# A change to a kernel

A Trainium2 kernel in Tile. Each change is traced through the code before it is run; then its result is given, and at the end why.

## The inputs

From the reference program:

~~~python
D_MODEL = 1024
BATCH = 1
SEQ = 2048
DEPTH = 1
CHUNK = 64
N_MIXERS = 2
CONV_WIDTH = 3
N_HEADS = 16
HEAD_DIM = D_MODEL // N_HEADS
LEFT_CHUNKS = 8
BAND = (LEFT_CHUNKS + 1) * CHUNK
MAX_REL_DIST = 256
N_REL = 2 * MAX_REL_DIST + 1
D_FF = (((8 * D_MODEL + 2) // 3 + 255) // 256) * 256
N_CONV_LAYERS = (DEPTH + N_MIXERS - 1) // N_MIXERS
N_ATTN_LAYERS = DEPTH // N_MIXERS
N_ADA = 6
RMS_EPS = 1e-6
NEG_INF = -1e30
kernel_name = "hybrid_conv_chunkattn_sandwich_adaln"
_drawn_inputs = setup_inputs
def setup_inputs(seed: int = 0) -> dict:
    key = jax.random.key(seed)
    ks = jax.random.split(key, 14)
    f32 = jnp.float32
    sd = D_MODEL ** -0.5
    x = jax.random.normal(ks[0], (BATCH, SEQ, D_MODEL), f32)
    c = jax.random.normal(ks[1], (BATCH, D_MODEL), f32)
    ada_w = jax.random.normal(ks[2], (DEPTH, D_MODEL, N_ADA * D_MODEL), f32) * (0.5 * sd)
    ada_b = jax.random.normal(ks[3], (DEPTH, N_ADA * D_MODEL), f32) * 0.02
    norm_gains = 1.0 + 0.02 * jax.random.normal(ks[4], (DEPTH, 4, D_MODEL), f32)
    conv_w_in = jax.random.normal(ks[5], (N_CONV_LAYERS, D_MODEL, 3 * D_MODEL), f32) * sd
    conv_w = jax.random.normal(ks[6], (N_CONV_LAYERS, CONV_WIDTH, D_MODEL), f32) * (CONV_WIDTH ** -0.5)
    conv_w_out = jax.random.normal(ks[7], (N_CONV_LAYERS, D_MODEL, D_MODEL), f32) * sd
    attn_w_qkv = jax.random.normal(ks[8], (N_ATTN_LAYERS, D_MODEL, 3 * D_MODEL), f32) * sd
    attn_rel_bias = jax.random.normal(ks[9], (N_ATTN_LAYERS, N_HEADS, N_REL), f32) * 0.1
    attn_w_out = jax.random.normal(ks[10], (N_ATTN_LAYERS, D_MODEL, D_MODEL), f32) * sd
    ffn_w_gate_up = jax.random.normal(ks[11], (DEPTH, D_MODEL, 2 * D_FF), f32) * sd
    ffn_w_down = jax.random.normal(ks[12], (DEPTH, D_FF, D_MODEL), f32) * (D_FF ** -0.5)
    return {"x": x, "c": c, "ada_w": ada_w, "ada_b": ada_b, "norm_gains": norm_gains,
            "conv_w_in": conv_w_in, "conv_w": conv_w, "conv_w_out": conv_w_out,
            "attn_w_qkv": attn_w_qkv, "attn_rel_bias": attn_rel_bias, "attn_w_out": attn_w_out,
            "ffn_w_gate_up": ffn_w_gate_up, "ffn_w_down": ffn_w_down}
def setup_inputs(seed=0):
    import zlib
    import numpy as np
    out = dict(_drawn_inputs(seed))
    spreads = {}
    factors = {'norm_gains': 3.769}
    for name, (base, spread) in spreads.items():
        noise = np.random.default_rng([zlib.crc32(name.encode()), seed]).standard_normal(out[name].shape)
        drawn = base * np.exp(spread * noise) if base else spread * noise
        out[name] = __import__('jax').numpy.asarray(drawn.astype(out[name].dtype))
    for name, factor in factors.items():
        out[name] = (out[name] * factor).astype(out[name].dtype)
    return out
~~~

## The kernel

This version passes the check below. Parts that the changes do not touch are left out, as marked.

~~~python
from contextlib import ExitStack
from functools import partial
import numpy as np
import concourse.bass as bass
import concourse.tile as tile
from concourse import mybir
from concourse._compat import with_exitstack
F32 = mybir.dt.float32
F32R = mybir.dt.float32r
AF = mybir.ActivationFunctionType
ALU = mybir.AluOpType
P = 128
D = 1024
T = 2048
FF = 2816
KD = D // P
NF = FF // P
FH = NF // 2
EPS = 1e-6
CH = 512
NU = 2
SUBS = ((0, 4), (4, 4), (8, 3))
# ... lines 23 to 31 stand in the diff
@with_exitstack
def hybrid_conv_layer(
    ctx: ExitStack,
    tc: tile.TileContext,
    x: bass.AP,
# ... lines 37 to 43 stand in the diff
    w_out: bass.AP,
    w_gu: bass.AP,
    w_down: bass.AP,
    out: bass.AP,
):
    nc = tc.nc
    class Engine:
        def __init__(self, engine):
# ... lines 52 to 57 left out
    V, A, PE, G, SP = map(Engine, (nc.vector, nc.scalar, nc.tensor, nc.gpsimd, nc.sync))
    const = ctx.enter_context(tc.tile_pool(name="const", bufs=1))
    bigs, pairs, raws, sb = (ctx.enter_context(tc.tile_pool(name=n, bufs=1)) for n in ("bigs", "pairs", "raws", "sb"))
    dram = ctx.enter_context(tc.tile_pool(name="dram", bufs=1, space=bass.MemoryType.DRAM))
    ps = ctx.enter_context(tc.tile_pool(name="ps", bufs=1, space=bass.MemoryType.PSUM))
    def big(name, dt=F32):
        return bigs.tile([P, 4, CH], dt, tag="big", bufs=NBIG, name=name)
    def raw(name):
        return raws.tile([P, CH], F32, tag="raw", bufs=NRAW, name=name)
    def pair(name):
        return pairs.tile([P, 2, CH], F32, tag="wp", bufs=NWP, name=name)
    def tmp(name):
        return sb.tile([P, CH + 2], F32, tag="tmp", bufs=NTMP, name=name)
    def small(n, name):
        return sb.tile([P, n], F32, tag="small", bufs=16, name=name)
    def bank(name):
        return ps.tile([P, CH], F32, tag="mm", bufs=8, name=name)
    now = [0]
    waiting = []
    def later(slots, f):
        waiting.append((now[0] + slots, len(waiting), f))
    def run(gen):
        def step():
            n = next(gen, None)
# ... lines 82 to 89 left out
            for w in sorted(ready, key=lambda w: w[:2]):
                waiting.remove(w)
                w[2]()
    def spare_bank():
        s = slots[min(int(now[0]), len(slots) - 1)]
        return s.ph.kind in ("in", "gu") or s.op not in ("P1", "P2")
    vt = const.tile([P, 112 + 24], F32, name="vt")[:, :112]
    A.dma_start(vt, vec)
# ... lines 98 to 104 stand in the diff
    mean = const.tile([P, 1], F32, name="mean")
    V.memset(mean, 1.0 / D)
    mhalf = const.tile([P, 4], F32, name="mhalf")
# ... lines 108 to 124 stand in the diff
            half = slice(h * CH, (h + 1) * CH)
            row = raw(f"c{ms[0]}_{h}")
            SP.dma_start(row, c_row[:, half].to_broadcast((P, CH)))
            todo = [(m, n) for m in ms for n in range(KD)]
            tiles = {}
            def load(i, half=half, todo=todo, tiles=tiles):
# ... lines 131 to 137 stand in the diff
            yield pace
            A.activation(row, row, AF.Silu)
            load(2)
            yield pace
            for i, (m, n) in enumerate(todo):
                load(i + 3)
                t = tiles.pop(i)
                V.tensor_tensor_reduce(t, t, row, 1.0, 0.0, ALU.mult, ALU.add, col(s2[m, h], n))
                yield pace
        for m in ms:
            i, which = m // 3, m % 3
            t = small(KD, f"mf{m}")
            V.tensor_tensor(t, s2[m, 0], s2[m, 1], ALU.add)
            b = vt[:, VB + m * KD : VB + (m + 1) * KD]
            if which == 0:
                V.tensor_tensor(mB[i], t, b, ALU.add)
            else:
                V.tensor_tensor(t, t, b, ALU.add)
                g = VG + (2 * i + which - 1) * KD
                if which == 1:
                    V.scalar_tensor_tensor(mA[i], t, 1.0, vt[:, g : g + KD], ALU.add, ALU.mult)
                else:
                    V.tensor_tensor(mG[i], t, vt[:, g : g + KD], ALU.mult)
            yield 1
    def root(v, name):
        q = sb.tile([P, 4], F32, tag="q", bufs=8, name=name + "q")
        G.tensor_tensor(q, v, mhalf, ALU.pow)
        yield 1
        return q
    def at_once(gen):
        while True:
            try:
                next(gen)
            except StopIteration as e:
                return e.value
    def diagonal(q, name):
        dg = tmp(name + "d")
        for t in range(4):
            V.tensor_scalar(dg[:, t * P : (t + 1) * P], ident, q[:, t : t + 1], None, ALU.mult)
        return dg
    def spread(dg, name):
        ps_ = bank(name + "b")
        PE.matmul(ps_, one, dg[:, :CH], start=True, stop=True)
        rb = sb.tile([P, CH], F32, tag="rb", bufs=NRB, name=name + "r")
        A.copy(rb, ps_)
        return rb
    def spread_later(q, name, put, lag=4):
        dg = diagonal(q, name)
        yield lag
        put(spread(dg, name))
    def keep_row(q, name):
        row = scratch([CH], name + "w")
        later(8, lambda: A.dma_start(row.rearrange("(p t) -> p t", t=4), q))
        return row
    def repeat_later(row, name, put):
        rb = sb.tile([P, CH], F32, tag="rb", bufs=NRB, name=name + "r")
        SP.dma_start(rb, row.rearrange("(a n) -> a n", a=1).to_broadcast((P, CH)))
        yield 8
        put(rb)
    def norm_of_sums(acc, name):
        st = bank(name + "s")
        for t in range(4):
            PE.matmul(st[:, t : t + 1], acc[:, t * P : (t + 1) * P], mean, start=True, stop=True)
        v = small(4, name + "v")
        V.tensor_scalar(v, st[:, :4], EPS, None, ALU.add)
        yield 1
        return (yield from root(v, name))
    def norm_of_rows(g, name, put):
        s = [small(4, f"{name}a{i}") for i in range(2)]
        rows = [(t, i) for t in range(4) for i in range(2)]
        xr = {}
        def load(k):
            if k < len(rows):
                t, i = rows[k]
                xr[k] = raw(f"xr{g}{t}{i}")
                r0 = g * CH + t * P
                SP.dma_start(xr[k], x[r0 : r0 + P, i * CH : (i + 1) * CH])
        load(0)
        yield 2
        for k, (t, i) in enumerate(rows):
            load(k + 1)
            yield 2
            A.activation(xr[k], xr[k], AF.Square, scale=1.0 / 32.0, accum_out=s[i][:, t : t + 1])
        yield 1
        v = small(4, name + "v")
        V.tensor_tensor(v, s[0], s[1], ALU.add)
        V.tensor_scalar(v, v, EPS, None, ALU.add)
        yield 1
        q = yield from root(v, name)
# ... lines 227 to 230 left out
    ops = ("A11", "A12", "A22", "S1", "S2", "S3", "S4")
    y_d = [{o: scratch([P, 4, CH], f"y{u}{o}") for o in ops} for u in range(NU)]
    act_d = [{o: scratch([P, FH, CH], f"act{u}{o}") for o in ops} for u in range(NU)]
    z_d = [[scratch([P, KD, CH], f"z{u}{c}") for c in range(2)] for u in range(NU)]
    x1_d = [[scratch([P, KD, CH], f"x1{u}{c}") for c in range(2)] for u in range(NU)]
    z2_d = [[scratch([P, KD, CH], f"z2{u}{c}") for c in range(2)] for u in range(NU)]
    weights = {"in": w_in, "out": w_out, "gu": w_gu, "down": w_down}
    kept = {}
    def width(kind, grp):
        return P * (SUBS[grp // 4][1] if kind == "down" else 4)
    def load_block(kind, grp, b):
        n = width(kind, grp)
        t = raw(f"{kind}{grp}b{b}")
        SP.dma_start(t[:, :n], weights[kind][grp, b][:, :n])
        return t[:, :n]
    class Blocks:
        NEEDS = {"P1": ("11",), "P2": ("21",), "P7": ("12", "22"), "P6": ("12", "22", "11+")}
        AFTER = {"P5": ("P2", "P6")}
        FROM = {"11": 0, "12": 1, "22": 2, "21": 3, "11+": 0}
        def __init__(self, kind, grp):
            self.kind, self.grp, self.b, self.split, self.summed = kind, grp, {}, {}, set()
        def load(self, op):
            for i in self.NEEDS.get(op, ()):
                if i not in self.b:
                    self.b[i] = load_block(self.kind, self.grp, self.FROM[i])
        def sum(self, op):
# ... lines 257 to 263 stand in the diff
                V.tensor_tensor(b["21"], b["21"], b["11+"], ALU.subtract)
                V.tensor_tensor(b["11+"], b["22"], b["11+"], ALU.subtract)
        def operand(self, op):
            return self.b[{"P1": "11", "P2": "21", "P3": "22", "P4": "21", "P5": "11+", "P6": "11+", "P7": "12"}[op]]
    class Between(Blocks):
        TURN = ("P1", "P3", "P5", "P2", "P7", "P6", "P4")
        NEEDS = {"P1": ("11",), "P3": ("22",), "P5": ("12",), "P2": ("21",)}
        AFTER = {"P5": ("P1",), "P6": ("P5",), "P4": ("P2",)}
        def sum(self, op):
            b = self.b
            if op == "P5":
                V.tensor_tensor(b["11"], b["12"], b["11"], ALU.subtract)
            elif op == "P7":
                V.tensor_tensor(b["12"], b["22"], b["12"], ALU.subtract)
            elif op == "P6":
                V.tensor_tensor(b["11"], b["22"], b["11"], ALU.subtract)
            elif op == "P4":
                V.tensor_tensor(b["21"], b["21"], b["11"], ALU.subtract)
        def operand(self, op):
            return self.b[{"P1": "11", "P3": "22", "P5": "11", "P2": "21", "P7": "12", "P6": "11", "P4": "21"}[op]]
    class Single:
        AFTER = {}
        def __init__(self, kind, grp, cols):
            self.kind, self.grp, self.cols = kind, grp, cols
        def load(self, op):
            self.t = raw(f"{self.kind}{self.grp}{op}")[:, : self.cols.stop - self.cols.start]
            if op in ("P1", "P2", "P3"):
                src = weights[self.kind][self.grp, {"P1": 0, "P2": 3, "P3": 2}[op]]
            else:
                src = kept[self.kind, self.grp, op]
            SP.dma_start(self.t, src[:, self.cols])
# ... lines 295 to 298 left out
    def sums_later(kind, grps, pace):
        for grp in grps:
            n = width(kind, grp)
            def done(op, t, grp=grp, n=n):
                kept[kind, grp, op] = scratch([P, CH], f"k{kind}{grp}{op}")
                later(3, lambda: A.dma_start(kept[kind, grp, op][:, :n], t))
            b11, b12 = (load_block(kind, grp, b) for b in (0, 1))
            yield pace
            b22 = load_block(kind, grp, 2)
            yield pace
            G.tensor_tensor(b11, b12, b11, ALU.subtract)
            done("P5", b11)
            b21 = load_block(kind, grp, 3)
            yield pace
            G.tensor_tensor(b12, b22, b12, ALU.subtract)
            done("P7", b12)
            yield pace
            G.tensor_tensor(b22, b22, b11, ALU.subtract)
            done("P6", b22)
            yield pace
            G.tensor_tensor(b21, b21, b22, ALU.subtract)
            done("P4", b21)
            yield pace
    class Weight:
        def __init__(self, kind, grp, op, of, keep=False, ks=None, whole_words=False):
            self.whole_words = whole_words
            self.kind, self.grp, self.op, self.of, self.keep = kind, grp, op, of, keep
            self.key = (kind, grp, op)
            self.n = width(kind, grp)
            if ks:
                self.n = len(ks) * P
                self.of = Single(kind, grp, slice(ks[0] * P, (ks[-1] + 1) * P))
            elif of:
                of.split[op] = self
        def whole(self):
            if self.of is None:
                self.w = pair(f"{self.kind}{self.grp}{self.op}k")
                SP.dma_start(self.w[:, :, : self.n], kept[self.key][:, :, : self.n])
        def blocks(self):
            if self.of:
                self.of.load(self.op)
        def sums(self):
            if self.of:
                for op in self.of.AFTER.get(self.op, ()):
                    advance("low", self.of.split[op].place)
                self.of.sum(self.op)
        def high(self):
            if self.of:
                self.t = self.of.operand(self.op)
                if self.whole_words:
                    return
                self.w = pair(f"{self.kind}{self.grp}{self.op}")
                A.copy(self.w[:, 0, : self.n].bitcast(F32R), self.t)
# ... lines 352 to 358 stand in the diff
                    later(lag, lambda: E.dma_start(kept[self.key][:, :, :n], w[:, :, :n]))
    class Phase:
        def __init__(self, kind, u):
            self.kind, self.u, self.name = kind, u, f"{kind}{u}"
            self.A = {}
            if kind == "in":
                turn = ((0,), (1,), (2,), (3,)) if u == 0 else ((1,), (0, 2), (3,))
# ... lines 366 to 371 left out
    class Slot:
        def __init__(self, ph, n, op, sub=0):
            self.ph, self.n, self.op, self.sub = ph, n, op, sub
            self.g = ph.state[n]
            self.key, self.ks, subs = 0, range(4), 1
            if ph.kind == "down":
                self.key, self.ks, subs = sub, range(SUBS[sub][1]), len(SUBS)
            elif ph.kind == "out" and op in ("P1", "P2"):
                self.ks, subs = (range(3), range(3, 4))[sub], 2
            self.first, self.last = sub == 0, sub == subs - 1
            if ph.kind == "in":
                self.grp = 3 * self.g.i + "cCb".index(self.g.what)
            else:
                self.grp = sub * 4 + n if ph.kind == "down" else n
# ... lines 386 to 408 left out
    class Group:
        def __init__(self, ph, n, what, i):
            self.ph, self.n, self.what, self.i = ph, n, what, i
            self.name = f"{ph.name}{what}{i}"
            self.done = set()
        def dst(self, c):
# ... lines 415 to 419 left out
            if c == "22" and self.ph.name == "in0":
                return raw(f"{self.name}_{c}")
            t = tmp(f"{self.name}_{c}")
            setattr(self, "t" + c, t)
            return t[:, 2:]
        def act(self, tok):
            k, pos = self.i % FH, 2 * (self.i // FH)
            if k not in self.ph.y:
                self.ph.y[k] = big(f"{self.ph.name}a{k}")
            return self.ph.y[k][:, pos + tok, :]
        def after(self, op):
            if op == "P1":
                self.c11 = self.dst("11")
                A.copy(self.c11, self.pa)
            elif op == "P2":
                V.tensor_tensor(self.c11, self.pb, self.c11, ALU.add)
                self.ready("11")
            elif op == "P6":
                self.c21 = self.dst("21")
                A.copy(self.c21, self.pa)
            elif op == "P5":
                self.c22 = self.dst("22")
                A.copy(self.c22, self.pa)
# ... lines 443 to 454 left out
        def ready_c(self, c, lower=0):
# ... lines 456 to 543 left out
    def add_square(acc, key, z, name, E=G, lag=1, in_turn=True):
# ... lines 545 to 549 left out
        if key not in acc:
            acc[key] = tmp(name)
            square(acc[key])
        else:
            sq = tmp(name)
# ... lines 555 to 560 left out
    def sums(t, d, k, name, own=None):
        s1, s2, s4 = (tmp(f"{name}{i}")[:, :CH] for i in (1, 2, 4))
# ... lines 563 to 585 left out
    def high(t, kn, name):
        hi = big(name + "h", F32R)
        A.copy(hi[:, :kn, :], t[:, :kn, :])
        return hi
    def low(t, hi, kn, name=None):
        lo = big(name + "l", F32R) if name else t.bitcast(F32R)
# ... lines 592 to 597 left out
    class Features:
# ... lines 599 to 601 left out
        def load(self, *keys):
            for key in keys:
                self.t[key] = big(f"{self.ph.name}{key}")
                self.src(self.t[key], *self.place[key])
        def scale(self, key, k4s=range(4)):
            tok, kk = self.place[key]
            for k4 in k4s:
                scaled(self.t[key], self.i, kk, self.rb[tok], k4)
        def shift(self, key, k4s=range(4)):
            for k4 in k4s:
                shifted(self.t[key], self.i, self.place[key][1], k4)
        def s1(self):
            V.tensor_tensor(self.t["c"], self.t["c"], self.t["d"], ALU.add)
        def s4(self):
            V.tensor_tensor(self.t["b"], self.t["b"], self.t["a"], ALU.subtract)
        SOURCE = {"A11": "a", "A12": "b", "S3": "e", "S2": "a", "S1": "c", "S4": "b", "A22": "d"}
        def high(self, op):
            self.hi[op] = high(self.t[self.SOURCE[op]], 4, self.ph.name + op)
        def low(self, op):
            self.ph.A[op, 0] = low(self.t[self.SOURCE[op]], self.hi[op], 4, self.ph.name + op)
        def upper(self, op, shift=False, less=None):
            t, name = self.t[self.SOURCE[op]], self.ph.name + op
            A_ = self.ph.A[op, 0] = big(name + "h", F32R), big(name + "l", F32R)
            for k4 in range(4):
                if shift:
                    self.shift(self.SOURCE[op], (k4,))
                if less:
                    a, b = (self.t[x] for x in less)
                    V.tensor_tensor(t[:, k4, :], a[:, k4, :], b[:, k4, :], ALU.subtract)
                A.copy(A_[0][:, k4, :], t[:, k4, :])
# ... lines 632 to 634 left out
        def lower(self, op, k4s):
            t, (hi, lo) = self.t[self.SOURCE[op]], self.ph.A[op, 0]
            for k4 in k4s:
                V.tensor_tensor(lo[:, k4, :], t[:, k4, :], hi[:, k4, :].bitcast(F32), ALU.subtract)
# ... lines 639 to 657 left out
    def loaded(ph, slots, first):
        d = (y_d if ph.kind == "out" else act_d)[ph.u]
        tiles = {}
        for n, s in enumerate(slots):
            if s.n == 0:
# ... lines 663 to 668 left out
                def load(op=op, k0=k0, k=k, t=tiles[op, s.key], name=name):
                    if not t:
                        t[0] = big(name)
                    SP.dma_start(t[0][:, k, :], d[op][:, k0 + k.start : k0 + k.stop, :])
                def upper(k=k, t=tiles[op, s.key], name=name):
                    if len(t) < 2:
                        t[1] = big(name + "h", F32R)
                    A.copy(t[1][:, k, :], t[0][:, k, :])
                def lower(op=op, key=s.key, k=k, t=tiles[op, s.key]):
                    lo = t[0].bitcast(F32R)
                    V.tensor_tensor(lo[:, k, :], t[0][:, k, :], t[1][:, k, :].bitcast(F32), ALU.subtract)
                    ph.A[op, key] = t[1], lo
                if ph.kind == "out" and op in ("A11", "A12", "S1", "S2"):
                    if s.sub == 0:
# ... lines 683 to 688 left out
                        def lower_of(src, last=last):
                            hi, lo = last()
# ... lines 691 to 704 left out
    slots, first, own = [], {}, {}
    for ph in phases:
        ph.last = ph is phases[-1]
        own[ph.name] = s = resident(ph) if ph.kind in ("in", "gu") else lockstep(ph)
        ph.y, ph.parts, ph.acc, ph.tiles_done = {}, {}, {}, [0, 0]
# ... lines 710 to 718 left out
    order, of = [], {}
# ... lines 720 to 727 left out
        ph = s.ph
        if ph.kind in ("out", "down"):
# ... lines 730 to 747 left out
        w.place = i
    steps = {"whole": [0, WHOLE], "blocks": [0, BLOCKS], "low": [0, LOW], "high": [0, HIGH], "sums": [0, SUMS]}
    BEFORE = {"low": "high", "high": "sums", "sums": "blocks"}
    def advance(step, to):
        st = steps[step]
        while st[0] <= to:
            if step in BEFORE:
                advance(BEFORE[step], st[0])
            getattr(order[st[0]], step)()
            st[0] += 1
    def supply(i):
        for step, (_, ahead) in steps.items():
# ... lines 760 to 763 left out
    def after_out(ph, tok):
        u = ph.u
        rb = {}
        yield 7
        q = yield from norm_of_sums(ph.acc[tok], f"n{u}{tok}")
        row = keep_row(q, f"n{u}{tok}")
# ... lines 770 to 772 left out
        tiles = {}
        def load(k):
            z, xt = raw(f"zz{u}{tok}{k}"), raw(f"xx{u}{tok}{k}")
            SP.dma_start(z, z_d[u][tok][:, k, :])
            SP.dma_start(xt, xt_d[u * 2 + tok, k // 4][:, (k % 4) * CH : (k % 4 + 1) * CH])
            tiles[k] = z, xt
# ... lines 779 to 794 left out
    def after_down(ph, tok):
        u = ph.u
        rb = {}
# ... lines 798 to 805 left out
        else:
            row = keep_row(q, f"o{u}{tok}")
            yield 18 + 10 * tok
            yield from repeat_later(row, f"o{u}{tok}", partial(put, rb, 0))
        tiles = {}
        def load(k):
            xt = raw(f"xo{u}{tok}{k}")
            SP.dma_start(xt, x1_d[u][tok][:, k, :])
            if ph.last:
                z = ph.z(tok, k)
            else:
                z = raw(f"zo{u}{tok}{k}")
                SP.dma_start(z, z2_d[u][tok][:, k, :])
            tiles[k] = z, xt
        load(0)
        yield 1
        load(1)
        yield 2
        for k in range(KD):
            if k + 2 < KD:
                load(k + 2)
            z, xt = tiles.pop(k)
            V.scalar_tensor_tensor(z, z, col(mG[1], k), rb[0], ALU.mult, ALU.mult)
            V.tensor_tensor(xt, xt, z, ALU.add)
# ... lines 830 to 834 left out
    def sums_of_squares(ph, sq, first):
        for t in range(4):
            PE.matmul(col(ph.st, t + 4 * first), sq[:, t * P : (t + 1) * P], mean, start=True, stop=True)
    def all_but_one(ph):
        ph.st = bank("lasts")
        sums_of_squares(ph, ph.acc[1], True)
    def last_half(ph):
        u, tok = ph.u, 1
        sums = {}
        def add_x(k):
            sums[k] = bank(f"lastx{k}")
            PE.matmul(sums[k], ident, ph.xt[k], start=True, stop=False, skip_group_check=True)
        v = small(4, "lastv")
        V.tensor_scalar(v, ph.st[:, 4:8], EPS, None, ALU.add)
        for k in ON_PE[:2]:
            add_x(k)
        sums_of_squares(ph, ph.sq, False)
        for k in ON_PE[2:]:
            add_x(k)
        V.tensor_tensor(v, v, ph.st[:, :4], ALU.add)
        q = at_once(root(v, "last"))
        dg = tmp("lastd")
        b, warm = bank("lastb"), bank("lastw")
        for t in range(4):
            c = slice(t * P, (t + 1) * P)
            V.tensor_scalar(dg[:, c], ident, q[:, t : t + 1], None, ALU.mult)
            PE.matmul(b[:, c], one, dg[:, c], start=True, stop=True)
        for _ in range(2):
            PE.matmul(warm, one, dg[:, :CH], start=True, stop=True)
        for k in LAST_TURN:
            z, xt = ph.z(tok, k), ph.xt[k]
            V.tensor_tensor(z, z, b, ALU.mult)
            if k in ON_PE:
                PE.matmul(sums[k], ident, z, start=False, stop=True, skip_group_check=True)
                A.copy(xt, sums[k])
                A.dma_start(out_tile(u, tok, k), xt)
            else:
                (G if k in ON_POOL else V).tensor_tensor(xt, xt, z, ALU.add)
                SP.dma_start(out_tile(u, tok, k), xt)
        yield
    def before_last(ph):
        ph.xt = {}
        for k in range(KD):
            ph.xt[k] = raw(f"xl{k}")
            SP.dma_start(ph.xt[k], x1_d[ph.u][1][:, k, :])
    for ph in phases:
        if ph.kind not in ("out", "down"):
            continue
        ph.zt = {}
        def z(tok, n, ph=ph):
            if (tok, n // 4) not in ph.zt:
                ph.zt[tok, n // 4] = big(f"{ph.name}z{tok}{n // 4}")
            return ph.zt[tok, n // 4][:, n % 4, :]
        def tile_ready(tok, n, zt, ph=ph):
            if not ph.last:
                d = (z_d if ph.kind == "out" else z2_d)[ph.u][tok]
                later(1, partial(SP.dma_start, d[:, n, :], zt))
        def half_ready(tok, ph=ph):
            run((after_out if ph.kind == "out" else after_down)(ph, tok))
        ph.z, ph.tile_ready, ph.half_ready = z, tile_ready, half_ready
    def from_xt(u):
# ... lines 896 to 919 stand in the diff
                sq[tok] = small(4, f"a{tok}")
# ... lines 921 to 964 stand in the diff
                    multiply(slots[first + n], (k,), follow=False)
        def follow(first, ns=range(3)):
            for n in ns:
                slots[first + n].g.after(slots[first + n].op)
        def passed(i):
# ... lines 970 to 1128 stand in the diff
                lower("S2", k - 1)
        lower("S2", 3)
# ... lines 1131 to 1143 stand in the diff
        f = first[ph.name]
        if ph.kind in ("out", "down"):
            loaded(ph, own[ph.name], f)
            continue
        turn = {}
        for i, s in enumerate(slots):
            if s.ph is ph and s.n == 0 and s.op not in turn:
                turn[s.op] = i
        def at(op, off, fn, turn=turn):
# ... lines 1153 to 1159 left out
        else:
            rb = {}
            src = lambda t, tok, kk, u=ph.u: SP.dma_start(t, x1_d[u][tok][:, kk * 4 : kk * 4 + 4, :])
            for tok, op in ((0, "P1"), (1, "P7")):
                go = lambda u=ph.u, tok=tok, rb=rb: run(repeat_later(rb1[u, tok], f"h{u}{tok}", partial(put, rb, tok)))
                at(op, -18 - 2 * ph.u, go)
            normalized(Features(ph, src, rb, 1), at, 2 * ph.u)
# ... lines 1167 to 1173 left out
    def multiply(s, ks=None, follow=True):
        g, op = s.g, s.op
        ks = ks or s.ks
        if s.first and op in ("P1", "P2", "P7") and ks[0] == 0:
            t = bank(f"{s.ph.name}{op}_{s.n}")
# ... lines 1179 to 1181 left out
        if s.w.whole_words:
            for k in ks:
                PE.matmul(acc, s.w.t[:, k * P : (k + 1) * P], s.ph.whole[op][:, k, :], start=False,
                          stop=k == s.ks[-1], skip_group_check=True)
            if follow:
                g.after(op)
            return
        hi, lo = s.ph.A[FEATURES[op], s.key]
        begin = s.first and op in ("P1", "P2", "P7")
        last = s.last and ks[-1] == s.ks[-1]
        for k in ks:
            c = slice((k - s.ks[0]) * P, (k - s.ks[0] + 1) * P)
            wh, wl = s.w.w[:, 0, c].bitcast(F32R), s.w.w[:, 1, c].bitcast(F32R)
            PE.matmul(acc, wh, hi[:, k, :], start=begin and k == 0, stop=False, skip_group_check=True)
            PE.matmul(acc, wl, hi[:, k, :], start=False, stop=False, skip_group_check=True)
            PE.matmul(acc, wh, lo[:, k, :], start=False, stop=last and k == ks[-1], skip_group_check=True)
        if last and follow:
# ... lines 1199 to 1214 left out
def kernel(x, c, ada_w, ada_b, norm_gains, conv_w_in, conv_w, conv_w_out,
# ... lines 1216 to 1218 left out
    cont = np.ascontiguousarray
    asn = np.asarray
    def blocks(w, pairs, subs):
        w = asn(w)
        half = w.shape[0] // 2
        r = np.zeros((len(subs) * len(pairs), 4, P, CH), np.float32)
        for s, (k0, kn) in enumerate(subs):
            for n, (c1, c2) in enumerate(pairs):
                for b, (h, c) in enumerate(((0, c1), (0, c2), (1, c2), (1, c1))):
                    t = w[h * half + k0 * P : h * half + (k0 + kn) * P, c * P : (c + 1) * P]
                    r[s * len(pairs) + n, b, :, : kn * P] = t.reshape(kn, P, P).transpose(1, 0, 2).reshape(P, kn * P)
        return r
    aw = asn(ada_w)[0]
    in_pairs = [p for j in range(4) for p in ((8 + j, 16 + j), (12 + j, 20 + j), (j, 4 + j))]
    gu_pairs = [(f + FH * i, NF + f + FH * i) for f in range(FH) for i in range(2)]
    arrays = {
        "x_d": cont(asn(x)[0]),
        "xt_d": cont(asn(x)[0].reshape(T // CH, CH, 2, 4, P).transpose(0, 2, 4, 3, 1)).reshape(T // CH, 2, P, 4 * CH),
        "vec_d": cont(np.concatenate([
# ... lines 1238 to 1245 stand in the diff
        "w_gu_d": blocks(asn(ffn_w_gate_up)[0], gu_pairs, SUBS[:1]),
        "w_down_d": blocks(asn(ffn_w_down)[0], [(i, i + 4) for i in range(4)], SUBS),
    }
    nc = bacc.Bacc("TRN2", target_bir_lowering=False, num_devices=1, dynamic_dma_scratch_size=256)
    args = [nc.dram_tensor(n, a.shape, F32, kind="ExternalInput").ap() for n, a in arrays.items()]
    args.append(nc.dram_tensor("out_d", (T // CH, 2, P, 4 * CH), F32, kind="ExternalOutput").ap())
    with tile.TileContext(nc) as tc:
        hybrid_conv_layer(tc, *args)
    r = run_bass_kernel_spmd(nc, [arrays], core_ids=[0])
    o = r.results[0]["out_d"].reshape(T // CH, 2, P, 4, CH).transpose(0, 4, 1, 3, 2)
    return cont(o).reshape(1, T, D)
~~~

## The check

Each version is built for the chip and then run in the instruction-level simulator with its race detector on. The run must end, and the outputs must be finite and agree with the reference within bounds. A version can fail by a data race, a semaphore race, a deadlock, NaN or inf, wrong values, a read of memory that it has not written, or a refusal by the build. The simulator fills memory that was never written with NaN and refuses most reads of bytes that still belong to an earlier tile. Tile gives a tile its slot at its first write; tiles of one tag take their slots in the order in which the code first writes them, while other ready work may be reordered; a deadlock over slots is found when the kernel is built.

## Change 1, to the kernel above

~~~diff
--- before.py
+++ after.py
@@ -23,9 +23,11 @@
 LEAD = 3
 UNSPLIT = {"P5": "c"}
 EARLY = 5
+LOW_ON_POOL = ()
+T3_ON_POOL = ()
 WHOLE, BLOCKS, SUMS, HIGH, LOW = 5, 9, 7, 5, 4
 NBIG, NWP, NRAW, NTMP, NRB = 17, 7, 16, 10, 2
-VB, VG, VW, VC = 0, 48, 80, 104
+VB, VG, VW = 0, 48, 80
 FEATURES = {"P1": "A11", "P2": "A12", "P3": "S4", "P4": "A22", "P5": "S1", "P6": "S2", "P7": "S3"}
 LEAD_TURN = ("P1", "P2", "P7", "P6", "P5", "P3", "P4")
 STEP_TURN = ("P1", "P2", "P6", "P5", "P3", "P7", "P4")
@@ -37,7 +39,6 @@
     xt_d: bass.AP,
     vec: bass.AP,
     eye: bass.AP,
-    ada1: bass.AP,
     ada: bass.AP,
     c_row: bass.AP,
     w_in: bass.AP,
@@ -98,7 +99,7 @@
     ident = const.tile([P, P], F32, name="ident")
     c_half = [tmp(f"c1_{h}")[:, :CH] for h in range(2)]
     for h in range(2):
-        A.dma_start(c_half[h], c_row[:, h * CH : (h + 1) * CH].to_broadcast((P, CH)))
+        A.dma_start(c_half[h][0:1, :], c_row[:, h * CH : (h + 1) * CH])
     A.dma_start(ident, eye)
     one = const.tile([P, P], F32, name="one")
     V.memset(one, 1.0)
@@ -108,17 +109,11 @@
     V.memset(mhalf, -0.5)
     carry = const.tile([P, KD, 2], F32, name="carry")
     V.memset(carry, 0.0)
-    cact = const.tile([P, KD], F32, name="cact")
-    A.activation(cact, vt[:, VC : VC + KD], AF.Silu)
     mA = [const.tile([P, KD], F32, name=f"mA{i}") for i in range(2)]
     mB = [const.tile([P, KD], F32, name=f"mB{i}") for i in range(2)]
     mG = [const.tile([P, KD], F32, name=f"mG{i}") for i in range(2)]
     def col(t, k):
         return t[:, k : k + 1]
-    def columns(row, r, n=4):
-        A.copy(r[0:1, : n * P], row[0:1, : n * P])
-        for c in range(n):
-            PE.transpose(row[:, c : c + 1], r[0:1, c * P : (c + 1) * P], ident[0:1, 0:1])
     def mods_later(ms, pace):
         s2 = {(m, h): sb.tile([P, KD], F32, tag="ms", bufs=4, name=f"ms{m}_{h}") for m in ms for h in range(2)}
         for h in range(2):
@@ -131,7 +126,7 @@
                 if i < len(todo):
                     m, n = todo[i]
                     tiles[i] = raw(f"ada{m}_{half.start}_{n}")
-                    SP.dma_start(tiles[i], ada[m - 1, n][:, half])
+                    SP.dma_start(tiles[i], ada[m, n][:, half])
             load(0)
             yield pace
             load(1)
@@ -257,7 +252,7 @@
             b = self.b
             if op in ("P7", "P6") and "T3" not in self.summed:
                 self.summed.add("T3")
-                V.tensor_tensor(b["12"], b["22"], b["12"], ALU.subtract)
+                (G if self.kind == "in" and self.grp in T3_ON_POOL else V).tensor_tensor(b["12"], b["22"], b["12"], ALU.subtract)
             if op == "P6":
                 V.tensor_tensor(b["11+"], b["12"], b["11+"], ALU.add)
             if op == "P5":
@@ -352,7 +347,7 @@
         def low(self):
             if self.of and not self.whole_words:
                 w, n = self.w, self.n
-                V.tensor_tensor(w[:, 1, :n].bitcast(F32R), self.t, w[:, 0, :n], ALU.subtract)
+                (G if self.place in LOW_ON_POOL else V).tensor_tensor(w[:, 1, :n].bitcast(F32R), self.t, w[:, 0, :n], ALU.subtract)
                 if self.keep:
                     kept[self.key] = scratch([P, 2, CH], f"k{self.kind}{self.grp}{self.op}")
                     E, lag = (SP, 1) if self.kind == "gu" else (A, 2)
@@ -896,24 +891,26 @@
         return lambda t, tok, kk: SP.dma_start(t, xt_d[u * 2 + tok, kk].rearrange("p (a b) -> p a b", a=4))
     def start():
         ph = phases[0]
-        rb, mods, rows, xr = {}, {}, {}, {}
+        rb, mods, xr = {}, {}, {}
         f = Features(ph, from_xt(0), rb, 0)
-        s2 = [sb.tile([P, KD], F32, tag="ms", bufs=4, name=f"ms1_{h}") for h in range(2)]
+        s2 = {(m, h): sb.tile([P, KD], F32, tag="ms", bufs=4, name=f"ms{m}_{h}") for m in (0, 1) for h in range(2)}
         two = lambda ap: ap.rearrange("p (a b) -> p a b", a=2)
         pair_of = lambda t, i: t[:, 2 * i : 2 * i + 2, :]
+        mBS = const.tile([P, KD // 2], F32, name="mBS")
         def load_rows(tok):
             xr[tok] = [big(f"xr{tok}_{i}") for i in range(2)]
             for r in range(4):
                 r0 = tok * CH + r * P
                 SP.dma_start(pair_of(xr[tok][r // 2], r % 2), two(x[r0 : r0 + P, :]))
-        def load_scale(q):
-            t = mods[1, q] = big(f"ada1_{q}")
+        def load_mods(m, q):
+            t = mods[m, q] = big(f"ada{m}_{q}")
             for i in range(2):
-                SP.dma_start(pair_of(t, i), two(ada[0, 2 * q + i]))
-        def load_shift(q):
-            t = mods[0, q] = big(f"ada0_{q}")
-            for i in range(2):
-                SP.dma_start(pair_of(t, i), two(ada1[2 * q + i]))
+                SP.dma_start(pair_of(t, i), two(ada[m, 2 * q + i]))
+        def load_half(key, i):
+            tok, kk = f.place[key]
+            if key not in f.t:
+                f.t[key] = big(f"{ph.name}{key}")
+            SP.dma_start(pair_of(f.t[key], i), two(xt_d[tok * 1, kk][:, 2 * i * CH : 2 * (i + 1) * CH]))
         sq = {}
         def squares(tok, rs):
             if tok not in sq:
@@ -921,44 +918,59 @@
             for r in rs:
                 t = pair_of(xr[tok][r // 2], r % 2)
                 A.activation(t, t, AF.Square, scale=1.0 / 32.0, accum_out=col(sq[tok], r))
-        def factor(tok, meanwhile=lambda: None):
+        def factor(tok):
             v = small(4, f"v{tok}")
             V.tensor_scalar(v, sq[tok], EPS, None, ALU.add)
             steps = root(v, f"r{tok}")
             next(steps)
-            meanwhile()
-            return diagonal(at_once(steps), f"r{tok}")
-        def shifts(q):
-            t = mods[0, q].rearrange("p a b -> p (a b)").rearrange("p (k n) -> p k n", k=KD)
-            rows[q] = bank(f"pms{q}")
-            for k in range(KD):
-                PE.matmul(rows[q][0:1, :256], col(cact, k), t[:, k, :], start=k == 0, stop=k == KD - 1)
-        def turned(q):
-            columns(rows[q], mods[0, q][:, 0, :], 2)
-        def scales(q, i):
+            return steps
+        def dots(m, q, i):
             for h in range(2):
-                t = mods[1, q][:, 2 * i + h, :]
-                V.tensor_tensor_reduce(t, t, c_half[h], 1.0, 0.0, ALU.mult, ALU.add, col(s2[h], 2 * q + i))
-        def fold(q):
+                t = mods[m, q][:, 2 * i + h, :]
+                V.tensor_tensor_reduce(t, t, c_half[h], 1.0, 0.0, ALU.mult, ALU.add, col(s2[m, h], 2 * q + i))
+        whole_dots = set()
+        def dots_mult(m, q, i):
+            for h in range(2):
+                t = mods[m, q][:, 2 * i + h, :]
+                G.tensor_tensor(t, t, c_half[h], ALU.mult)
+        def dots_sum(m, q, i):
+            t = pair_of(mods[m, q], i)
+            A.activation(t, t, AF.Copy, accum_out=col(s2[m, 0], 2 * q + i))
+            whole_dots.add((m, q))
+        def fold(m, q):
             n = slice(2 * q, 2 * q + 2)
-            t = small(2, f"mf{q}")
-            V.tensor_tensor(t, s2[0][:, n], s2[1][:, n], ALU.add)
-            V.tensor_tensor(t, t, vt[:, VB + KD + n.start : VB + KD + n.stop], ALU.add)
-            V.scalar_tensor_tensor(mA[0][:, n], t, 1.0, vt[:, VG + n.start : VG + n.stop], ALU.add, ALU.mult)
-            V.tensor_tensor(mB[0][:, n], rows[q][:, :2], vt[:, VB + n.start : VB + n.stop], ALU.add)
-        def mult(key, k4):
-            t = f.t[key][:, k4, :]
-            V.tensor_tensor(t, t, rb[f.place[key][0]], ALU.mult)
-        def shift(key, k4):
-            t, k = f.t[key][:, k4, :], f.place[key][1] * 4 + k4
-            A.activation(t, t, AF.Identity, bias=col(mB[0], k), scale=col(mA[0], k))
-        def upper(op, k4):
+            t = small(2, f"mf{m}{q}")
+            if (m, q) in whole_dots:
+                t = s2[m, 0][:, n]
+            else:
+                V.tensor_tensor(t, s2[m, 0][:, n], s2[m, 1][:, n], ALU.add)
+            b = vt[:, VB + m * KD + n.start : VB + m * KD + n.stop]
+            if m == 0:
+                V.tensor_tensor(mB[0][:, n], t, b, ALU.add)
+            else:
+                t2 = small(2, f"mg{q}")
+                V.tensor_tensor(t2, t, b, ALU.add)
+                V.scalar_tensor_tensor(mA[0][:, n], t2, 1.0, vt[:, VG + n.start : VG + n.stop], ALU.add, ALU.mult)
+        def mult(key, ks):
+            f.scale(key, ks)
+        shift_of = lambda key, k: col(mB[0], f.place[key][1] * 4 + k)
+        def planes(op):
             if (op, 0) not in ph.A:
                 ph.A[op, 0] = big(f"{ph.name}{op}h", F32R), big(f"{ph.name}{op}l", F32R)
-            A.copy(ph.A[op, 0][0][:, k4, :], f.t[f.SOURCE[op]][:, k4, :])
-        def lower(op, k4):
-            hi, lo = ph.A[op, 0]
-            V.tensor_tensor(lo[:, k4, :], f.t[f.SOURCE[op]][:, k4, :], hi[:, k4, :].bitcast(F32), ALU.subtract)
+            return ph.A[op, 0]
+        def upper(op, k):
+            key = f.SOURCE[op]
+            if op in ("A11", "A12", "A22"):
+                A.activation(planes(op)[0][:, k, :], f.t[key][:, k, :], AF.Identity, bias=shift_of(key, k))
+            else:
+                A.copy(planes(op)[0][:, k, :], f.t[key][:, k, :])
+        def lower(op, k, E=V):
+            key = f.SOURCE[op]
+            hi, lo = planes(op)
+            if op in ("A11", "A12", "A22"):
+                V.scalar_tensor_tensor(lo[:, k, :], f.t[key][:, k, :], shift_of(key, k), hi[:, k, :].bitcast(F32), ALU.add, ALU.subtract)
+            else:
+                E.tensor_tensor(lo[:, k, :], f.t[key][:, k, :], hi[:, k, :].bitcast(F32), ALU.subtract)
         def products(first, ks, ns=range(3)):
             for k in ks:
                 for n in ns:
@@ -970,159 +982,149 @@
             now[0] = i
             due()
         load_rows(0)
-        load_scale(0)
-        load_shift(0)
-        f.load("a")
+        load_mods(1, 0)
+        load_mods(0, 0)
+        load_half("a", 0)
+        advance("blocks", 1)
+        load_half("a", 1)
         advance("blocks", 2)
-        load_scale(1)
-        load_shift(1)
+        load_mods(1, 1)
+        load_mods(0, 1)
         advance("blocks", 4)
         f.load("b")
-        load_scale(2)
-        load_shift(2)
+        load_mods(1, 2)
+        load_mods(0, 2)
         advance("blocks", 7)
-        load_shift(3)
+        load_mods(1, 3)
+        load_mods(0, 3)
         load_rows(1)
-        load_scale(3)
         advance("blocks", 9)
         f.load("c")
         advance("blocks", 12)
         f.load("d")
         advance("blocks", 15)
-        def split(key, op, ks):
-            for k in ks:
-                shift(key, k)
-                upper(op, k)
-                lower(op, k)
         w = tmp("w")[:, :CH]
         V.memset(w, 1.0)
         b = bank("wb")
         def warm(n):
             for _ in range(n):
                 PE.matmul(b, one, w, start=True, stop=True)
+        warm(2)
+        cb = [bank(f"cb{h}") for h in range(2)]
+        for h in range(2):
+            PE.matmul(cb[h], one[0:1, :], c_half[h][0:1, :], start=True, stop=True)
         warm(8)
-        squares(0, range(4))
+        squares(0, (0, 1))
         for h in range(2):
-            A.activation(c_half[h], c_half[h], AF.Silu)
-        dg = factor(0)
+            A.activation(c_half[h], cb[h], AF.Silu)
+        squares(0, (2, 3))
+        steps = factor(0)
+        dots(1, 0, 0)
+        dg = diagonal(at_once(steps), "r0")
         rb[0] = spread(dg, "r0")
-        scales(0, 0)
-        scales(0, 1)
-        shifts(0)
+        warm(4)
+        dots(1, 0, 1)
+        fold(1, 0)
+        dots(0, 0, 0)
+        dots(0, 0, 1)
+        fold(0, 0)
         advance("high", 0)
-        for k in range(3):
-            mult("a", k)
-        turned(0)
-        warm(2)
-        fold(0)
-        mult("a", 3)
+        mult("a", (0,))
+        upper("A11", 0)
         advance("low", 0)
-        for k in range(2):
-            shift("a", k)
+        mult("a", (1,))
+        lower("A11", 0)
+        upper("A11", 1)
+        advance("high", 1)
+        lower("A11", 1)
+        advance("high", 2)
+        advance("low", 2)
+        products(0, range(2))
+        for i in range(2):
+            dots_mult(0, 1, i)
+        dots(1, 1, 0)
+        dots(1, 1, 1)
+        fold(1, 1)
+        advance("high", 4)
+        advance("low", 4)
+        products(3, range(2), range(2))
+        dots_sum(0, 1, 0)
+        dots_sum(0, 1, 1)
+        mult("a", (2, 3))
+        fold(0, 1)
+        for k in (2, 3):
             upper("A11", k)
             lower("A11", k)
-            advance("high", 1 + k)
-            advance("low", 1 + k)
-        products(0, range(2))
-        scales(1, 0)
-        scales(1, 1)
-        shifts(1)
-        advance("high", 4)
-        advance("low", 4)
-        products(3, range(2), range(1))
-        turned(1)
-        fold(1)
-        products(4, range(2), range(1))
-        split("a", "A11", range(2, 4))
-        products(0, range(2, 4))
-        for k in range(4):
-            mult("b", k)
-        shifts(2)
-        scales(2, 0)
-        scales(2, 1)
-        products(3, range(2, 4), range(1))
+        products(0, range(2, 4), range(5))
+        for i in range(2):
+            dots_mult(0, 2, i)
+        dots(1, 2, 0)
+        dots(1, 2, 1)
+        fold(1, 2)
+        mult("b", (0, 1))
+        advance("high", 7)
+        dots_sum(0, 2, 0)
+        dots_sum(0, 2, 1)
+        fold(0, 2)
+        for k in (0, 1):
+            upper("A12", k)
+            lower("A12", k)
+        follow(0, range(3))
+        products(5, range(2), range(3))
+        for i in range(2):
+            dots_mult(0, 3, i)
         squares(1, range(2))
-        turned(2)
-        advance("high", 7)
-        products(4, range(2, 4), range(1))
         advance("low", 7)
+        follow(3, range(2))
+        dots(1, 3, 0)
+        dots(1, 3, 1)
+        fold(1, 3)
+        mult("b", (2, 3))
+        advance("high", 9)
+        advance("low", 9)
+        products(8, range(2), range(2))
+        dots_sum(0, 3, 0)
+        dots_sum(0, 3, 1)
+        fold(0, 3)
+        for k in (2, 3):
+            upper("A12", k)
+            lower("A12", k)
         squares(1, range(2, 4))
-        fold(2)
-        shifts(3)
-        v = small(4, "v1")
-        V.tensor_scalar(v, sq[1], EPS, None, ALU.add)
-        steps = root(v, "r1")
-        next(steps)
-        shift("b", 0)
-        upper("A12", 0)
-        scales(3, 0)
-        lower("A12", 0)
-        shift("b", 1)
-        upper("A12", 1)
-        scales(3, 1)
-        dg = at_once(steps)
-        lower("A12", 1)
-        turned(3)
-        fold(3)
-        dg = diagonal(dg, "r1")
-        products(5, range(2), range(1))
+        products(5, range(2, 4), range(5))
+        steps = factor(1)
+        dg = diagonal(at_once(steps), "r1")
         rb[1] = spread(dg, "r1")
-        products(6, range(2), range(1))
-        advance("sums", 12)
-        shift("b", 2)
-        upper("A12", 2)
-        mult("c", 0)
-        lower("A12", 2)
-        mult("c", 1)
-        shift("b", 3)
-        upper("A12", 3)
-        lower("A12", 3)
-        follow(0, range(3))
-        mult("c", 2)
-        mult("c", 3)
-        products(5, range(2, 4), range(2))
-        follow(3, range(2))
-        advance("high", 9)
-        follow(5, range(1))
-        advance("low", 8)
-        follow(6, range(1))
-        products(7, range(4), range(1))
-        for k in range(4):
-            shift("c", k)
-        advance("low", 9)
-        products(8, range(4), range(1))
-        follow(7, range(1))
-        products(9, range(4), range(1))
+        V.tensor_tensor(mBS, mB[0][:, :4], mB[0][:, 4:], ALU.add)
+        advance("sums", 10)
         f.t["e"] = big(f"{ph.name}e")
         def e(k):
+            mult("c", (k,))
             V.tensor_tensor(f.t["e"][:, k, :], f.t["a"][:, k, :], f.t["c"][:, k, :], ALU.subtract)
             upper("S3", k)
+        advance("high", 10)
         e(0)
-        advance("high", 10)
+        advance("low", 10)
         e(1)
-        follow(8, range(1))
-        advance("low", 10)
         lower("S3", 0)
+        advance("sums", 12)
         advance("high", 11)
-        advance("low", 11)
-        follow(9, range(1))
         lower("S3", 1)
         e(2)
+        advance("low", 11)
         advance("high", 12)
         e(3)
+        lower("S3", 2)
         advance("low", 12)
-        lower("S3", 2)
         lower("S3", 3)
         products(10, range(2))
         products(10, range(2, 4))
+        follow(5, range(5))
         passed(10)
-        for k in range(4):
-            mult("d", k)
-            shift("d", k)
         advance("sums", 15)
         advance("high", 15)
         for k in range(4):
-            V.tensor_tensor(f.t["a"][:, k, :], f.t["d"][:, k, :], f.t["e"][:, k, :], ALU.subtract)
+            mult("d", (k,))
+            V.scalar_tensor_tensor(f.t["a"][:, k, :], f.t["d"][:, k, :], shift_of("d", k), f.t["e"][:, k, :], ALU.add, ALU.subtract)
             upper("S2", k)
             if k:
                 advance("low", 12 + k)
@@ -1131,13 +1133,17 @@
         follow(10)
         ph.whole = {op: f.t[key] for op, key in UNSPLIT.items()}
         for k in range(4):
-            V.tensor_tensor(f.t["c"][:, k, :], f.t["c"][:, k, :], f.t["d"][:, k, :], ALU.add)
+            V.scalar_tensor_tensor(f.t["c"][:, k, :], f.t["c"][:, k, :], col(mBS, k), f.t["d"][:, k, :], ALU.add, ALU.add)
             if k:
                 advance("sums", 15 + k)
         advance("high", 18)
-        f.s4()
+        def s4():
+            for k in range(4):
+                V.scalar_tensor_tensor(f.t["b"][:, k, :], f.t["b"][:, k, :], shift_of("b", k), f.t["a"][:, k, :], ALU.add, ALU.subtract)
+        s4()
         for i, step in ((15, partial(f.high, "S4")), (16, partial(f.low, "S4")),
-                        (17, partial(f.high, "A22")), (18, partial(f.low, "A22")),
+                        (17, lambda: [upper("A22", k) for k in range(4)]),
+                        (18, lambda: [lower("A22", k) for k in range(4)]),
                         (22, partial(f.high, "S1")), (23, partial(f.low, "S1"))):
             schedule(i, step)
     for ph in phases[1:]:
@@ -1238,8 +1244,7 @@
             asn(ada_b)[0].reshape(48, P), asn(norm_gains)[0].reshape(32, P),
             asn(conv_w)[0].reshape(24, P), asn(c)[0].reshape(8, P)]).T),
         "eye_d": np.eye(P, dtype=np.float32),
-        "ada1_d": cont(aw[:, :D].reshape(2, 4, P, 4, 256).transpose(3, 0, 2, 1, 4)).reshape(8, P, D),
-        "ada_d": cont(aw[:, D:].T.reshape(5, KD, P, D)),
+        "ada_d": cont(aw.T.reshape(6, KD, P, D)),
         "c_row_d": cont(asn(c)[0].reshape(1, D)),
         "w_in_d": blocks(asn(conv_w_in)[0], in_pairs, SUBS[:1]),
         "w_out_d": blocks(asn(conv_w_out)[0], [(i, i + 4) for i in range(4)], SUBS[:1]),
~~~

### Trace

1. The diff in order.
 - Constants: `LOW_ON_POOL` and `T3_ON_POOL` are empty tuples; `VC` goes. `ada1` goes, and `ada` gains row m=0.
 - `c_half` is loaded into partition 0 only; `cact` and `columns` go.
 - `mods_later` indexes `ada[m, n]`.
 - `start()`: four `ms` tiles, a `mBS` const, `load_mods`, `load_half`, `dots`, `dots_mult`, `dots_sum`, a new `fold`, and shifts folded into `upper`/`lower`.
 - The startup order changes: banks `cb0` and `cb1` are added, the `pms` banks go, and products of slots 0..9 are reordered (tag `mm`, 8 banks).
 - S1, S2, S4 and A22 take their shift inside the operation.

2. Pool choices. Both tuples are empty, so `G if ... in ()` always yields V. Both sites compute as before.

3. `ada`. `aw.T.reshape(6, KD, P, D)` puts output columns m*1024 + n*128 + p at `[m, n][p]`. The old array began at column D and was indexed by m-1, so `ada[m, n]` names the same data for m ≥ 1. For m=0 it gives the shift, matching `which == 0` → `mB`. Shapes agree.

4. `c_half`: who writes partitions 1..127? The DMA fills `c_half[h][0:1, :]`. Then `PE.matmul(cb[h], one[0:1, :], c_half[h][0:1, :], start=True, stop=True)` has K=1, so each of 128 output partitions gets 1.0 × c. `A.activation(c_half[h], cb[h], AF.Silu)` then writes all 128 partitions before `dots` reads them. The output is 512 fp32, one bank. This closes.

5. `dots_sum` and `fold`. `dots_mult` on G multiplies SBUF tiles by `c_half`, legal since no PSUM is touched. The Copy with `accum_out=col(s2[m, 0], 2*q+i)` sums 2×512 products, the whole dot. `fold` then takes `s2[m, 0][:, n]` alone, so column `s2[0, 1]` for q ≥ 1 is never read. For q=0 both halves come from `dots`. The `small` tile replaced in this branch is never written, so it takes no slot. Closed.

6. Shift algebra. `mult` calls `f.scale`; the body of `scaled` is left out. If it applies mA and rb, then A11 hi = a+shift and lo = (a+shift)-hi. S3 = a-c needs a and c to have the same feature half for the shift to cancel, and `mBS = mB[:, :4] + mB[:, 4:]` fits c in half 0 and d in half 1. S2 = d+shift-e, S4 = b+shift-a. The `place` map is left out, but nothing printed contradicts these. In-place reuse: `a` becomes S2 after its last A11 read, and `b` becomes S4 after A12 is split. d stays unshifted until A22 is read at 17 and 18.

7. Tag `big`, 17 slots. First writes: xr0 (2), the eight ada tiles, a, b, xr1 (2), c, d: 16. A11h is the seventeenth; A11l can use an xr0 slot, whose readers (`squares(0, ...)`) are earlier. The old order also had 16 before A11h. No cycle here.

8. Tag `wp`, 7 slots. `advance("high", 7)` follows `products(0, range(2, 4), range(5))`, which issues the last matmuls of slots 0..4; weights 5..9 then hold five slots. Closed.

9. Which ops are slots 0..9? Slots 0..4 are multiplied before any A12 exists, so they use A11, which `FEATURES` gives to P1 only. `EARLY = 5` matches. Slots 5..9 come after A12 and before S3, so they are P2; slots 10..12 follow S3, so P7.

10. Which banks does each hold? `if s.first and op in ("P1", "P2", "P7") and ks[0] == 0: t = bank(...)` takes a fresh bank for each P1 and each P2. `after("P1")` only copies: `A.copy(self.c11, self.pa)`. P6 has `begin` false and so matmuls with start=False, and `after("P6")` reads `self.pa`. So `pa` must stay with P1's sum until P6, for all five groups: five banks held. `after("P2")` reads `self.pb`, a separate bank, freed only after that read. Lines 1179 to 1181 are left out, but the printed `pa` and `pb` uses fix these roles.

11. Does the old order agree with five plus three? Old: slot 5, then `spread(dg, "r1")`, then slot 6: 5+1+1+1 = 8. Slots 5 and 6 finish and `follow(5, range(1))` comes before slot 7; `follow(6, ...)` and the spread's copy free more before 8 and 9. P7 for three groups again gives 5+3 = 8. The count of eight fits.

12. New order by hand. `wb`, `cb0`, `cb1` and the r0 spread bank are all used up before or around the first products. `products(0, range(2))` takes 3 banks, `products(3, range(2), range(2))` takes 2: five `pa`. `follow(0, range(3))` and `follow(3, range(2))` copy these but cannot release them (step 10). `products(5, range(2), range(3))`: at k=0 slots 5, 6 and 7 take banks 6, 7 and 8. All eight are now held.

13. Next bank writer: `products(8, range(2), range(2))`, k=0, slot 8. It needs a ninth bank, slot 9 a tenth, and `spread(dg, "r1")` an eleventh. What could free one? A `pb` of slots 5..7 is freed by `V.tensor_tensor(self.c11, self.pb, self.c11, ALU.add)`, which is in `follow(5, range(5))`. That stands after `products(10, range(2, 4))`. Moreover those sums need `products(5, range(2, 4), range(5))`, written after slot 8's first matmul.

14. Could reordering save it? `products(5, range(2, 4), ...)` for slots 5..7 needs no new bank, so the banks alone do not hold it back. If it ran early, the P2 read could come from `follow(5, ...)`, but the same tag is first written in code order, and slot 10's P7 in group 0 also takes a bank before that `follow` in the code. Those three first writes follow slot 8's, so they do not block the read itself. But A12 columns 2 and 3, the early matmuls and the `follow` all lie beyond slot 8's blocked matmul on PE's in-order program. The Trainium skill states that matmuls start and complete in program order, so the remaining k=2,3 matmuls written after slot 8's wait behind it. The cycle stands unless the scheduler hoists all of this past the blocked matmul.

15. Weighing: the numeric rewrites of steps 3 to 6 show no printed fault. The eight PSUM banks are oversubscribed: ten accumulators plus the r1 spread are opened before any is released. The forecast is a slot deadlock over tag `mm`, found when the kernel is built.

Verdict before the run: it deadlocks (chance of passing: 10 in 100).

### Result

The version deadlocked.

~~~text
DeadlockException: Deadlock detected!
Tile in3b0_730 (needed by I-731, InstDMACopy from kernel.py::57) is waiting for a slot of tag 'raw' of pool 'raws' (bufs=16); all of that tag's slots are held by in0b0_219, in0b1_205, in0b2_207, in0b3_181, in1b0_221, in1b1_209, in1b2_211, in1b3_183, in2b0_223, in2b1_213, in2b2_215, in2b3_185, in3b1_726, in3b2_728, in3b3_199, in4b3_201.
Tile in0P2_3_486 (needed by I-487, InstMatmult from kernel.py::57) is waiting for a slot of tag 'mm' of pool 'ps' (bufs=8); all of that tag's slots are held by in0P1_0_299, in0P1_1_303, in0P1_2_307, in0P1_3_341, in0P1_4_345, in0P2_0_432, in0P2_1_436, in0P2_2_440.
If the tiles on a line above must be live at the same time, raise bufs= for their tag or give some of them another tag.
  line 1257, in kernel: with tile.TileContext(nc) as tc:
~~~

## Trying a fix

Step 13 found it: `in0P2_3_486` is slot 8's accumulator. The holders of tag `mm` are five `in0P1` banks and `in0P2_0` to `in0P2_2`, freed only by the late `follow(5, range(5))`. The `raw` line looks like its consequence: look-ahead loads behind blocked work.

~~~diff
--- before.py
+++ after.py
@@ -1083,5 +1083,4 @@
         advance("high", 9)
         advance("low", 9)
-        products(8, range(2), range(2))
         dots_sum(0, 3, 0)
         dots_sum(0, 3, 1)
@@ -1091,5 +1090,8 @@
             lower("A12", k)
         squares(1, range(2, 4))
-        products(5, range(2, 4), range(5))
+        products(5, range(2, 4), range(3))
+        follow(5, range(3))
+        products(8, range(4), range(2))
+        follow(8, range(2))
         steps = factor(1)
         dg = diagonal(at_once(steps), "r1")
@@ -1119,5 +1121,4 @@
         products(10, range(2))
         products(10, range(2, 4))
-        follow(5, range(5))
         passed(10)
         advance("sums", 15)
~~~

Five P1 banks stay. Slots 5 to 7 make eight, and their `follow` frees three before slots 8 and 9 open two. Their own `follow` comes before the r1 spread and the three P7 banks, so the count never passes eight. Weights 5 to 9 still finish before `advance("high", 10)`. The left-out `ready_c` may take `tmp` tiles earlier, and the new arithmetic, not yet run, could hide a wrong value. Passing is likely. Chance of passing: 82 in 100.

The patched version read memory that it had not written, or went out of bounds.

~~~text
RuntimeError: Attempt to read data for sbuf tensor in0P2_410 (id: 80) accessed memory that's uninitialized
~~~

### A second try, on top of the first

The run shows the slot deadlock over `mm` gone; a second fault that it hid now shows. `in0P2_410` is the weight pair that `high` creates for group 0's P2, slot 5. `advance("high", 7)` fills plane 0 of the pairs up to slot 7. Change 1 then writes `products(5, range(2), range(3))` before `advance("low", 7)`. `multiply` reads `wl` from `s.w.w[:, 1, c]`, but only `low` writes plane 1, so slots 5, 6 and 7 all read it unwritten. The old order had `advance("low", 7)` first. A repair has to supply the low planes before these first products; moving that call does so for all three slots. The other startup products already follow their `low`: 2 for slots 0 to 2, 4 for 3 and 4, 9 for 8 and 9, 12 for 10 to 12.

~~~diff
--- before.py
+++ after.py
@@ -1071,9 +1071,9 @@
             lower("A12", k)
         follow(0, range(3))
+        advance("low", 7)
         products(5, range(2), range(3))
         for i in range(2):
             dots_mult(0, 3, i)
         squares(1, range(2))
-        advance("low", 7)
         follow(3, range(2))
         dots(1, 3, 0)
~~~

`low` for slots 5 to 7 now writes plane 1 before any matmul reads it, and `advance("high", 7)` still comes first, so no pair or bank is added. The A12 columns 0 and 1 are split by then, and each `fold` precedes the columns that use it. What remains open is the numeric rewrite of the shifts, which rests on the left-out `scaled` and `place`, and `ready_c`. By hand it agrees, so passing is likely. Chance of passing: 85 in 100.

The patched version passed the check.

The run confirms that both build-time ordering and values now hold in the simulator, including the shift algebra; the patched version was not run on a chip. The patch cures both faults. It gives up the early half of slots 8 and 9, whose matmuls now follow all of A12's columns. No hunk was tested alone. Which name P7's new bank takes stands in the left-out lines 1179 to 1181: if it is `pb`, the late `follow(5, range(5))` would also have read P7's banks for groups 0 to 2, and the first patch mends that too by putting the P2 reads before P7. Two wordings need correcting. The first cause reads as if `follow(5, range(5))` freed all eight holders; the P1 banks are read again later, by P6's `A.copy(self.c21, self.pa)` and P5's `A.copy(self.c22, self.pa)`. "only `low` writes plane 1" holds for split weights; `whole` does `SP.dma_start(self.w[:, :, : self.n], ...)`.

## Why change 1 failed

A bank of tag `mm` passes to a new tile only after the last use of its old one, so at each first write the accumulators still awaiting a read have to leave one free. The code's `bufs=8` sets the limit. Before the change, P2 reads were staggered between the opening of P2 slots.

The deadlock hid a second fault with its own rule: a matmul over a split weight has to be written after both `high` and `low` of that weight. Tile orders a read behind the writes written before it; a read written earlier than its producer gets the memory as it stands, and the simulator refuses it where those bytes were never written, as here for `in0P2_410`. The old startup called `advance("low", 7)` ahead of every P2 product; the change put slots 5 to 7 first.

On a chip. The build stops while the instructions are being ordered, so no program exists and nothing reaches a chip.

The trace in hindsight. The verdict was right, by the true cause of the deadlock. Steps 12 and 13 decided it, on the five lasting banks of step 10.

Step 14 is false where it puts "A12 columns 2 and 3" and the `follow` on "PE's in-order program": the columns come from `A.activation` and `V.scalar_tensor_tensor`, and the P2 follow is a V add. The skill's matmul order also governs execution, not how Tile orders ready work, so that step only guessed why nothing was hoisted.

Step 15 found no fault but the banks, yet a second was printed in the diff. Step 8 counted the `wp` slots without asking whether the low plane was written, and step 12 passed over `products(5, range(2), range(3))` ahead of `advance("low", 7)`.

Steps 6, 10 and 11 rested partly on left-out lines; the result fits step 10's lasting banks, and the passing run bears out step 6's algebra within the check's bounds. The trace never counted `raw`; that wait went away with no edit to its tag or its loads, which fits a consequence.

To carry over. When a change reorders accumulating matmuls over a fixed set of PSUM slots, count the banks still awaiting a later use at each new first write, and check that the last use that releases one is written before the write that would exceed the count. Then check each moved matmul against the writers of all its operands, both planes of a split weight included; a deadlock at build hides a read of unwritten memory.
